# A change to a kernel

A Trainium2 kernel in raw Bass. Each change is traced through the code before it is run; then its result is given, and at the end why.

## The inputs

From the reference program:

~~~python
D_MODEL = 1024
BATCH = 1
SEQ = 512
DEPTH = 2
GRID_W = 64
CTX_LEN = 256
HEAD_DIM = 64
MIX_HEADS = D_MODEL // HEAD_DIM
A_Q_HEADS = MIX_HEADS // 2
A_KV_HEADS = A_Q_HEADS // 4
B_Q_HEADS = MIX_HEADS - A_Q_HEADS
B_KV_HEADS = B_Q_HEADS // 4
WINDOW = 128
BLOCK = 128
NA_ROWS = 8
NA_COLS = 16
NA_QCOLS = 16
NA_KCOLS = NA_QCOLS + NA_COLS
C_HEADS = D_MODEL // (2 * HEAD_DIM)
C_V_DIM = 2 * HEAD_DIM
D_FF = 4 * D_MODEL
ROPE_THETA = 10000.0
EPS = 1e-6
A_QW = A_Q_HEADS * HEAD_DIM
A_KVW = A_KV_HEADS * HEAD_DIM
B_QW = B_Q_HEADS * HEAD_DIM
B_KVW = B_KV_HEADS * HEAD_DIM
EVEN_WIDTHS = (A_QW, A_KVW, A_KVW, B_QW, B_KVW, B_KVW)
EVEN_IN = A_QW + 2 * A_KVW + B_QW + 2 * B_KVW
EVEN_OUT = A_QW + B_QW
C_QKW = C_HEADS * 2 * HEAD_DIM
C_VW = C_HEADS * C_V_DIM
ODD_IN = 2 * C_QKW + C_VW
CONV_CH = D_MODEL // 4
CONV_WIDTH = 31
ATT_WIDTH = 3 * D_MODEL // 8
N_ATT_HEADS = ATT_WIDTH // HEAD_DIM
DILATION_PAIRS = ((128, 1), (512, 4), (2048, 16))
ATT_BLOCK = 128
N_MOD = 6
def setup_inputs(seed=0):
    out = dict(first_inputs(seed))
    for name, value in second_inputs(seed + 1).items():
        if name != "x":
            out[name + "_2"] = value
    return out
def setup_inputs(seed=0):
    import zlib
    import numpy as np
    out = dict(_drawn_inputs(seed))
    spreads = {}
    factors = {'norm1_g': 5.637,
     'a_sink': 8.0,
     'b_rpb': 8.0,
     'lam_q1': 8.0,
     'lam_k1': 3.196,
     'lam_q2': 3.333,
     'subln_g': 6.189,
     'norm1_w_2': 3.652,
     'conv_a_b_2': 8.0,
     'ln_a_w_2': 21.166,
     'ln_a_b_2': 52.612,
     'lb_gamma_2': 5.688,
     'rec_norm_w_2': 6.145,
     'norm2_w_2': 6.507}
    for name, (base, spread) in spreads.items():
        noise = np.random.default_rng([zlib.crc32(name.encode()), seed]).standard_normal(out[name].shape)
        drawn = base * np.exp(spread * noise) if base else spread * noise
        out[name] = jnp.asarray(drawn.astype(out[name].dtype))
    for name, factor in factors.items():
        out[name] = (out[name] * factor).astype(out[name].dtype)
    return out
~~~

## The kernel

This version passes the check below. Parts that the changes do not touch are left out, as marked.

~~~python
import math
from contextlib import ExitStack
import numpy as np
import concourse.bass as bass
from concourse import mybir
F32 = mybir.dt.float32
I32 = mybir.dt.int32
ALU = mybir.AluOpType
ACT = mybir.ActivationFunctionType
AX_X = mybir.AxisListType.X
P = 128
D = 1024
KT = D // P
S = 512
# ... lines 15 to 57 left out
    def add(kind, layer, groups=(), **more):
# ... lines 59 to 62 left out
    for layer in range(2):
# ... lines 64 to 88 left out
    for layer in (2, 3):
# ... lines 90 to 175 left out
def build(nc, a, out):
    PHASES, CHUNKS = plan()
    with ExitStack() as ctx:
        def sb(name, shape, dt=F32):
            return ctx.enter_context(nc.sbuf_tensor(name, shape, dt))
        def sem(name):
            return ctx.enter_context(nc.semaphore(name))
        ps = ctx.enter_context(nc.psum_tensor("ps", [P, 8, 512], F32))
        psf = ps[:, :, :].rearrange("p b n -> p (b n)")
# ... lines 185 to 206 left out
        small = sb("small", [P, 64])
# ... lines 208 to 234 left out
        SUBT = carve(P)
# ... lines 236 to 290 left out
        def own_values(hx):
            return ps[:, SO_BANK[hx], :].rearrange("p (t v) -> p t v", t=4)[:, :, 64 * hx:64 * hx + 64]
# ... lines 293 to 348 left out
        o_ready = sem("o_ready")
        y_ready = sem("y_ready")
        yt_ready = sem("yt_ready")
# ... lines 352 to 381 left out
        root_scale = sem("root_scale")
# ... lines 383 to 387 left out
        o_squares = sem("o_squares")
        o_inv = sem("o_inv")
# ... lines 390 to 478 left out
        def phase_index(kind, layer, nth=0):
# ... lines 480 to 554 left out
        def y_target(layer, pair):
            its = value_items(layer)
            kind, h, n = (its[pair] if layer == 1 else its[2 * pair])[:3]
# ... lines 558 to 574 left out
        O_BANK, Y_BANK = 6, 7
# ... lines 576 to 583 left out
                sp.dma_start(aring[:, k % ARING, :], a[f"ada{layer}"][nb]).then_inc(ada_arrived[k % ARING], 16)
            load(csil[:, 0, :], a["cond"][:, 0, :], cond_in)
            load(csil[:, 1, :], a["cond"][:, 1, :], cond_in)
            load(adab[:], a["ada_b"], cond_in)
            for k in range(ARING):
                first_mod(k)
            for kt in range(KT):
                load(X[:, kt, :], a["xT"][kt], x_in)
            load(ident[:], a["ident"])
            load(gvec[:], a["norm_g"])
            load(fin_g[:], a["fin_g"])
            def chunk(c):
                name, nb, k0, nk = CHUNKS[c]
                if c >= RING:
                    sp.wait_ge(chunk_done, c - RING + 1)
                sp.dma_start(ring[:, c % RING, 0:nk, :], a[name][nb, :, k0:k0 + nk, :]).then_inc(w_arrived[c % RING], 16)
            for c in range(RING):
                chunk(c)
            for k in range(ARING, mod_base[1] + ARING):
                first_mod(k)
            for c in range(RING, len(CHUNKS)):
                chunk(c)
            for kt in range(KT):
                sp.wait_ge(out_ready, kt + 1)
                sp.dma_start(out[kt], H[:, kt, 0:S]).then_inc(out_stored, 16)
            sp.wait_ge(out_stored, 16 * KT)
        @block.tensor
        def _(pe):
            def attention(layer):
                its, vals = ATT[layer], value_items(layer)
                base, vbase, p2, ybase = att_base[layer], val_base[layer], pt2_base[layer], yt_base[layer]
                pb, pt, yt = buffers(layer)
                per = 2 if layer == 1 else 1
                seconds = [sum(key_tiles(v) > 4 for v in vals[:j + 1]) for j in range(len(vals))]
                def scores(i):
                    q, ks, _ = pieces(layer, its[i])
                    if i >= 2:
                        pe.wait_ge(probs_ready, base + i - 1)
                    for k, off_ in ks:
                        n = 1
                        for d in k.shape[1:]:
                            n *= d
                        mm = nc.tensor.matmul(s_slot(i)[:, off_:off_ + n], q, k, start=True, stop=True)
                    mm.then_inc(scores_ready, 1)
                def turn(j):
                    nt = key_tiles(vals[j])
                    if layer == 1:
                        pe.wait_ge(probs_mixed, j + 1)
                    else:
                        pe.wait_ge(probs_ready, base + j + 1)
                    if j >= 1:
                        pe.wait_ge(pt_copied_act, vbase + j)
                        if seconds[j - 1]:
                            pe.wait_ge(pt_copied_dve, p2 + seconds[j - 1])
                    for t in range(nt):
                        src = pb[:, 2 * (j % 2) if layer == 1 else j % 2, t * P:(t + 1) * P]
                        mm = nc.tensor.transpose(ps[:, PT_BANK[t // 4], (t % 4) * P:(t % 4 + 1) * P], src, ident[:, :])
                    mm.then_inc(pt_ready, 1)
                def values(j):
                    nt = key_tiles(vals[j])
                    vt = pieces(layer, vals[j] if layer != 1 else vals[j])[2]
# ... lines 645 to 652 stand in the diff
                    mm.then_inc(o_ready, 1)
                def turn_y(y):
                    pe.wait_ge(y_ready, vbase + (y + 1) * (1 if layer == 1 else 2))
                    if y >= 1:
                        pe.wait_ge(yt_taken, ybase + y)
# ... lines 658 to 673 stand in the diff
                nt = cols // P
                if g.n >= NSLOT:
                    pe.wait_ge(group_freed[g.slot], g.freed_before)
                pe.wait_ge(sq_summed, (KT - 2) * (n + 1))
                for t in range(nt):
                    nc.tensor.matmul(slot[:, t:t + 1], ACC[:, t * P:(t + 1) * P], ones[:, 0:1], start=t == 0, stop=False,
                                     skip_group_check=True)
                if i == double:
                    pe.wait_ge(sqg_summed, KT - 2)
                    for t in range(nt):
                        nc.tensor.matmul(slot[:, 8 + t:9 + t], ACCG[:, t * P:(t + 1) * P], ones[:, 0:1], start=False, stop=False,
                                         skip_group_check=True)
                    pe.wait_ge(sqg_ready, KT)
                    for t in range(nt):
                        nc.tensor.matmul(slot[:, 8 + t:9 + t], SQG[:, 1, t * P:(t + 1) * P], ones[:, 0:1], start=False, stop=True,
                                         skip_group_check=True)
                pe.wait_ge(sq_ready, KT * (n + 1))
                for t in range(nt):
                    mm = nc.tensor.matmul(slot[:, t:t + 1], SQ[:, 1, t * P:(t + 1) * P], ones[:, 0:1], start=False, stop=True,
                                          skip_group_check=True)
                mm.then_inc(stats_ready, 1)
                pe.wait_ge(stats_inv, n + 1)
                for t in range(nt):
                    mm = nc.tensor.matmul(slot[:, t * P:(t + 1) * P], roots[:, 1, t:t + 1].broadcast_to([P, P]), ident[:, :],
                                          start=True, stop=True)
                if i == double:
                    for t in range(nt):
                        mm = nc.tensor.matmul(slot[:, 512 + t * P:512 + (t + 1) * P], roots[:, 3, t:t + 1].broadcast_to([P, P]), ident[:, :],
                                              start=True, stop=True)
                mm.then_inc(rstd_spread, 1)
            def conv(i):
                n = conv_phases.index(i)
                pe.wait_ge(conv_ready, 2 * n + 2)
                for b in range(2):
                    mm = nc.tensor.matmul(ps[:, 0, :], ones4[:], AC[:, b, :], start=b == 0, stop=b == 1)
                mm.then_inc(ln_mean, 1)
                pe.wait_ge(ln_step, n + 1)
                for b in range(2):
                    mm = nc.tensor.matmul(ps[:, 1, :], ones4[:], AQ[:, b, :], start=b == 0, stop=b == 1)
                mm.then_inc(ln_mean, 1)
            def scan(i):
                n = scan_phases.index(i)
                for b in range(3):
                    blk = 3 * n + b
                    for d in range(2):
                        pe.wait_ge(unit_ready, 2 * blk + d + 1)
                        for hx in range(2):
                            rows = slice(64 * hx, 64 * hx + 64)
                            for j in range(d, 4):
                                r = pair_index(blk, d, hx, j)
                                if r >= 2:
                                    pe.wait_ge(pair_taken, r - 1)
                                for t in (range(j, 4) if d == 0 else range(j)):
                                    lhs, rhs = KF[rows, d, j * P:(j + 1) * P], QF[rows, d, t * P:(t + 1) * P]
                                    if t == j:
                                        lhs, rhs = KS[rows, j * P:(j + 1) * P], QR[rows, b, t * P:(t + 1) * P]
                                    x = {(2, 0): 0, (3, 1): 1, (3, 0): 2, (1, 3): 4, (0, 2): 3, (0, 3): 5}.get((t, j))
                                    if x is not None:
                                        rhs = QX[rows, x, :]
                                    mm = nc.tensor.matmul(ps[:, r % 2, t * P:(t + 1) * P], lhs, rhs, start=True, stop=True)
                                mm.then_inc(pair_ready, 1)
                        for li in range(7):
# ... lines 736 to 739 left out
                            for t in range(4):
                                mm = nc.tensor.matmul(ps[:, 2 + v % 2, t * P:(t + 1) * P], WL[:, 7 * d + li, t * P:(t + 1) * P],
# ... lines 742 to 749 left out
                        for hx in range(2):
# ... lines 751 to 753 left out
                            for t in range(4):
                                for j in range(4):
                                    mm = nc.tensor.matmul(ps[:, SO_BANK[hx], t * P:(t + 1) * P], AM[:, hx, j, t * P:(t + 1) * P],
# ... lines 757 to 759 left out
            def turn_rec(blk):
# ... lines 761 to 763 left out
                for t in range(4):
                    mm = nc.tensor.transpose(ps[:, 5, t * P:(t + 1) * P], SO[:, t, :], ident[:, :])
# ... lines 766 to 768 left out
            for i, ph in enumerate(PHASES):
# ... lines 770 to 772 left out
                elif kind == "linear":
                    for g in ph["groups"]:
                        product(pe, g)
                elif kind == "attention":
                    attention(layer)
                elif kind == "conv":
                    conv(i)
                elif kind == "scan":
# ... lines 781 to 783 left out
        def _(act):
            chain = Chain(act, act_chain)
            def take(g):
# ... lines 787 to 793 left out
                if role == "rope_q":
                    nc.scalar.activation(QT[:, j, 0:g.cols], slot[:, 0:g.cols], ACT.Copy, scale=0.125).then_inc(freed, 1)
                    act.drain().then_inc(rope_in, 1)
                elif role == "rope_k":
                    nc.scalar.activation(KTT[:, j, 0:T], slot[:, 0:T], ACT.Copy).then_inc(freed, 1)
                    act.drain().then_inc(rope_in, 1)
                elif role == "va":
                    nc.scalar.activation(V0[:, 0:6, :], slot[:, 0:768].rearrange("p (t v) -> p t v", t=6), ACT.Copy).then_inc(freed, 1)
                elif role == "vbt":
                    grid = slot[:, 0:S].rearrange("p (r c) -> p r c", c=GRID)
                    for m, c0 in enumerate((0, 8, 24, 32)):
                        nc.scalar.activation(VBT[:, m * 256:(m + 1) * 256].rearrange("p (r c) -> p r c", c=32), grid[:, :, c0:c0 + 32], ACT.Copy)
                    nc.scalar.activation(VBT[:, 1024:1280], slot[:, S:T], ACT.Copy).then_inc(freed, 1)
                    act.drain().then_inc(vbt_ready, 1)
                elif role == "vb":
                    n = 8 if j == 0 else 2
                    nc.scalar.activation(V0[:, 6 + 8 * j:6 + 8 * j + n, :], slot[:, 0:n * P].rearrange("p (t v) -> p t v", t=n), ACT.Copy).then_inc(freed, 1)
                elif role == "relu":
                    nc.scalar.activation(HID1[:, j, 0:g.cols], slot[:, 0:g.cols], ACT.Relu).then_inc(freed, 1)
                    act.drain().then_inc(relu_ready, 1)
                elif role == "gate_a":
                    nc.scalar.activation(SGA[:, j, :], slot[:, 0:S], ACT.Sigmoid).then_inc(freed, 1)
                    act.drain().then_inc(sig_ready, 1)
                elif role == "q2":
                    nc.scalar.activation(Q2[0:64, j, :], slot[0:64, 0:S], ACT.Copy, scale=0.125)
                    nc.scalar.activation(X[64:P, 2 * j:2 * j + 2, S:T], slot[64:P, 0:S].rearrange("p (a t) -> p a t", a=2), ACT.Copy,
                                         scale=0.125).then_inc(freed, 1)
                elif role == "v2":
                    nc.scalar.activation(V2[:, :, j * P:(j + 1) * P], slot[:, 0:S].rearrange("p (t v) -> p t v", t=4), ACT.Copy).then_inc(freed, 1)
                elif role in ("silu_q", "silu_g"):
                    dst = QR if role == "silu_q" else GR
                    nc.scalar.activation(dst[:, j, :], slot[:, 0:S], ACT.Silu).then_inc(freed, 1)
                elif role == "z":
                    nc.scalar.activation(LF[:, j, :], slot[:, 0:S], ACT.Sigmoid)
                    nc.scalar.activation(KR[:, j, :], slot[:, 0:S], ACT.Sigmoid, scale=-1.0).then_inc(freed, 1)
                    act.drain().then_inc(z_ready, 1)
                elif role.startswith("ffn"):
                    n = ffn_groups.index(g)
                    blk = j if role == "ffn_gate" else NB2 + j
                    u = (UG if role == "ffn_gate" else UV)[:, j % 2, :]
                    if n >= 4:
                        act.wait_ge(hid_ready, n // 2 - 1)
                    nc.scalar.activation(u, slot[:, 0:S], ACT.Copy, scale=CFW[:, blk, 1:2]).then_inc(conv_first, 1)
                    if role == "ffn_val" and j >= 1:
                        gelu(n // 2 - 1)
                    if role == "ffn_val" and j == NB2 - 1:
                        gelu(n // 2)
            def gelu(n):
                act.wait_ge(conv_out, 2 * n + 1)
                if n >= 2:
                    act.wait_ge(hid_ready, n - 1)
                nc.scalar.activation(GL[:, n % 2, :], UG[:, n % 2, :], ACT.Gelu).then_inc(gelu_ready, 1)
            def attention(layer):
                its, vals = ATT[layer], value_items(layer)
                base, vbase, ybase = att_base[layer], val_base[layer], yt_base[layer]
                pb, pt, yt = buffers(layer)
                per = 2 if layer == 1 else 1
                def probs(i):
                    item = its[i]
                    n = key_tiles(item) * P
                    act.wait_ge(max_ready, base + i + 1)
                    if layer != 1 and i >= 2:
                        act.wait_ge(pt_ready, vbase + i - 1)
                    if layer == 1 and i >= 4:
                        act.wait_ge(pt_ready, vbase + i // 2 - 1)
                    if item[0] in ("a", "ca"):
                        nc.scalar.activation(small[:, 8 + i % 4:9 + i % 4], SINK[:, item[1]:item[1] + 1], ACT.Exp,
                                             bias=small[:, i % 4:i % 4 + 1])
                    nc.scalar.activation(pb[:, i % 4 if layer == 1 else i % 2, 0:n], s_slot(i)[:, 0:n], ACT.Exp, bias=small[:, i % 4:i % 4 + 1],
                                         accum_out=small[:, 4 + i % 4:5 + i % 4]).then_inc(probs_ready, 1)
                def copy_pt(j):
                    n = min(key_tiles(vals[j]), 4) * P
                    act.wait_ge(pt_ready, vbase + j + 1)
# ... lines 867 to 899 stand in the diff
                    act.wait_ge(sq_summed, (KT - 2) * n + j - 2)
                nc.scalar.activation(dst[:, 0:cols], X[:, j, 0:cols], ACT.Square).then_inc(sq_ready, 1)
                if norm_phases[n] == double:
                    dst = ACCG if j == 0 else SQG[:, j % 2, :]
                    if j >= 3:
                        act.wait_ge(sqg_summed, j - 2)
                    nc.scalar.activation(dst, X[:, j, 0:S], ACT.Square, scale=fin_g[:, 0, j:j + 1]).then_inc(sqg_ready, 1)
            def norm(i, ph):
                n = norm_phases.index(i)
                g = ph["groups"][0]
                slot = psf[:, g.slot * 1024:(g.slot + 1) * 1024]
                cols, nt = ph["cols"], ph["cols"] // P
                nc.scalar.activation(roots[:, 0, KT - 1:KT], small[:, 40:41], ACT.Sqrt)
                act.wait_ge(stats_ready, n + 1)
                nc.scalar.activation(roots[:, 0, 0:nt], slot[:, 0:nt], ACT.Sqrt, bias=small[:, 40:41]).then_inc(stats_root, 1)
                if i == double:
                    act.wait_ge(mean_ready, 1)
                    nc.scalar.activation(roots[:, 2, 0:nt], roots[:, 2, 0:nt], ACT.Sqrt, bias=small[:, 40:41]).then_inc(mean_root, 1)
                if ph["kind"] == "final":
                    return
                layer = ph["layer"]
                for kt in range(KT):
                    for lo, hi, s in ranges(cols):
                        act.wait_ge(scaled_ready, KT * n + kt + 1)
                        x = nc.scalar.activation(H[:, kt, lo:hi], H[:, kt, lo:hi], ACT.Identity,
                                                 bias=mod[:, layer, (SH1 if ph["which"] == 1 else SH2) + kt, s:s + 1])
                    x.then_inc(h_ready, 1)
            def conv(i):
                n = conv_phases.index(i)
                for b in range(2):
                    act.wait_ge(ln_x, 3 * n + 1)
                    nc.scalar.activation(AQ[:, b, :], AC[:, b, :], ACT.Square)
                act.drain().then_inc(ln_step, 1)
                act.wait_ge(ln_mean, 2 * n + 2)
                nc.scalar.activation(R[:, 0:S], ps[:, 1, :], ACT.Sqrt, bias=small[:, 40:41]).then_inc(ln_root, 1)
                for b in range(2):
                    act.wait_ge(ln_x, 3 * n + 2 + b)
                    nc.scalar.activation(H[:, b, 0:S], AC[:, b, :], ACT.Silu, scale=CAV[:, b, 1:2], bias=CAV[:, b, 2:3])
            def fetch_mod(k):
                layer, nb, _ = mod_items[k]
                if k >= ARING:
                    act.wait_ge(ada_used, k - ARING + 1)
                act.dma_start(aring[:, k % ARING, :], a[f"ada{layer}"][nb]).then_inc(ada_arrived[k % ARING], 16)
            def fetch_mods(share):
                for k in share:
                    if k + ARING < len(mod_items):
                        fetch_mod(k + ARING)
            def logarithms(n):
                for b in range(6):
                    act.wait_ge(gate_clamped, 6 * n + b + 1)
                    nc.scalar.activation(LF[:, b, :], LF[:, b, :], ACT.Ln)
                    nc.scalar.activation(LTMP[:, b, :], LTMP[:, b, :], ACT.Ln).then_inc(log_ready, 1)
            def scan(i):
                n = scan_phases.index(i)
                def decays(u):
                    if u >= 6:
                        return
                    d = u % 2
                    act.wait_ge(diff_ready, 6 * n + u + 1)
                    nc.scalar.activation(WL[:, 7 * d:7 * d + 7, :], WL[:, 7 * d:7 * d + 7, :], ACT.Exp)
                    nc.scalar.activation(QF[:, d, :], QF[:, d, :], ACT.Exp)
                    nc.scalar.activation(KF[:, d, :], KF[:, d, :], ACT.Exp)
                    nc.scalar.activation(ET[:, 3 * d:3 * d + 3], ET[:, 3 * d:3 * d + 3], ACT.Exp).then_inc(decay_ready, 1)
                decays(0)
                for u in range(6):
                    blk, d = 3 * n + u // 2, u % 2
                    decays(u + 1)
                    for hx in range(2):
                        hh = 2 * blk + hx
                        for j in range(d, 4):
# ... lines 970 to 974 left out
                            nc.scalar.activation(AM[:, hx, j, lo:hi], ps[:, r % 2, lo:hi], ACT.Copy).then_inc(pair_taken, 1)
                    if d == 0:
                        continue
                    for hx in range(2):
# ... lines 979 to 982 left out
                        nc.scalar.activation(SQR[:, hx, :].rearrange("p (t v) -> p t v", t=4), own_values(hx), ACT.Square, scale=0.125).then_inc(sosq_ready, 1)
# ... lines 984 to 990 left out
            for i, ph in enumerate(PHASES):
# ... lines 992 to 1007 left out
                elif kind == "linear":
# ... lines 1009 to 1018 left out
                elif kind == "attention":
                    attention(layer)
                elif kind == "conv":
                    conv(i)
                elif kind == "scan":
# ... lines 1024 to 1026 left out
        def _(dve):
# ... lines 1028 to 1032 left out
            def take(g):
# ... lines 1034 to 1072 left out
                elif role == "plain_k":
# ... lines 1074 to 1076 left out
                elif role == "v1":
                    nc.vector.tensor_copy(V1[:, :, j * P:(j + 1) * P], slot[:, 0:768].rearrange("p (t v) -> p t v", t=6)).then_inc(freed, 1)
                elif role == "k2":
                    nc.vector.tensor_copy(K2[:, j, :], slot[:, 0:S]).then_inc(freed, 1)
                elif role == "vr":
                    nc.vector.tensor_copy(VR[:, :, j * P:(j + 1) * P], slot[:, 0:S].rearrange("p (t v) -> p t v", t=4)).then_inc(freed, 1)
                elif role == "val_a":
# ... lines 1084 to 1086 left out
                elif role == "residual":
# ... lines 1088 to 1095 left out
            def attention(layer):
                its, vals = ATT[layer], value_items(layer)
                base, vbase, ybase = att_base[layer], val_base[layer], yt_base[layer]
                pb, pt, yt = buffers(layer)
                per = 2 if layer == 1 else 1
                def maxima(i):
                    item = its[i]
                    n = key_tiles(item) * P
                    dve.wait_ge(scores_ready, base + i + 1)
                    s = s_slot(i)
                    if item[0] == "a":
                        q = item[2]
                        masks = []
                        if q > 0:
                            masks.append((C, 0))
                        if q < 3:
                            masks.append((C + P if q == 0 else 512, 1))
                        for off_, m in masks:
                            chain(nc.vector.tensor_tensor(s[:, off_:off_ + P], s[:, off_:off_ + P], WIN[:, m, :], ALU.add))
                    if item[0] == "b":
                        v = (0, 1, 1, 2)[item[2]]
                        chain(nc.vector.tensor_tensor(s[:, 0:256], s[:, 0:256], BM[:, item[1], v, :], ALU.add))
                    if item[0] == "e":
                        o = 384 - P * item[2]
                        chain(nc.vector.tensor_tensor(s[:, 0:512], s[:, 0:512], BIAS[:, item[1], o:o + 512], ALU.add))
                    nm = small[:, i % 4:i % 4 + 1]
                    if item[0] in ("a", "ca"):
                        chain(nc.vector.tensor_reduce(small[:, 48 + i % 8:49 + i % 8], s[:, 0:n], AX_X, ALU.max))
                        nc.vector.tensor_scalar(nm, small[:, 48 + i % 8:49 + i % 8], SINK[:, item[1]:item[1] + 1], -1.0, ALU.max, ALU.mult).then_inc(max_ready, 1)
                    else:
                        nc.vector.tensor_reduce(nm, s[:, 0:n], AX_X, ALU.max, negate=True).then_inc(max_ready, 1)
                def inverse(i):
                    item = its[i]
                    dve.wait_ge(probs_ready, base + i + 1)
                    l = small[:, 4 + i % 4:5 + i % 4]
                    inv = small[:, 12 + i % 4:13 + i % 4]
                    if item[0] in ("a", "ca"):
                        chain(nc.vector.tensor_tensor(l, l, small[:, 8 + i % 4:9 + i % 4], ALU.add))
                    if layer == 1 and i % 2:
                        chain(nc.vector.reciprocal(inv, l))
                        i0 = i - 1
                        nc.vector.scalar_tensor_tensor(out=inv, in0=inv, scalar=LAMS[:, 7:8], in1=small[:, 4 + i0 % 4:5 + i0 % 4],
                                                       op0=ALU.mult, op1=ALU.mult).then_inc(inv_ready, 1)
                    else:
                        nc.vector.reciprocal(inv, l).then_inc(inv_ready, 1)
                def mix(j):
                    dve.wait_ge(inv_ready, base + 2 * j + 2)
                    n = 6 * P
                    i1 = 2 * j + 1
                    nc.vector.scalar_tensor_tensor(out=pb[:, 2 * (j % 2), 0:n], in0=pb[:, 2 * (j % 2) + 1, 0:n],
                                                   scalar=small[:, 12 + i1 % 4:13 + i1 % 4], in1=pb[:, 2 * (j % 2), 0:n],
                                                   op0=ALU.mult, op1=ALU.add).then_inc(probs_mixed, 1)
                    i0 = 2 * j
                    nc.vector.tensor_scalar(small[:, 28 + j % 4:29 + j % 4], small[:, 12 + i0 % 4:13 + i0 % 4], P ** -0.5, None,
                                            ALU.mult).then_inc(root_scale, 1)
                def copy_pt(j):
                    n = key_tiles(vals[j])
                    if n <= 4:
                        return
                    dve.wait_ge(pt_ready, vbase + j + 1)
                    if j >= 2:
                        dve.wait_ge(o_ready, vbase + j - 1)
                    nc.vector.tensor_copy(pt[:, j % 2, 512:n * P], ps[:, PT_BANK[1], 0:(n - 4) * P]).then_inc(pt_copied_dve, 1)
                def take_y(y):
                    dve.wait_ge(yt_ready, ybase + y + 1)
                    src = ps[:, Y_BANK, (y % 2) * P:(y % 2 + 1) * P]
                    dst = y_target(layer, y)
                    if layer == 1:
                        nc.vector.tensor_scalar(dst, src, SUBG, 1.0 - LAM_INIT, ALU.mult, ALU.mult).then_inc(yt_taken, 1)
                    else:
                        if len(dst.shape) == 3:
                            src = src.rearrange("p (r c) -> p r c", c=16)
# ... lines 1168 to 1187 stand in the diff
                    dve.wait_ge(ada_arrived[k % ARING], 16 * (k // ARING + 1))
                    for c in reversed(range(w)):
                        wt = aring[:, k % ARING, :]
                        if c == 1:
                            x = nc.vector.tensor_tensor_reduce(JUNK[:], wt, csil[:, 1, :], 1.0, adab[:, layer, nb:nb + 1],
                                                               ALU.mult, ALU.add, mod[:, layer, nb, 1:2])
                            x.then_inc(ada_first, 1)
                            firsts[0] += 1
                            dve.wait_ge(ada_first, firsts[0])
                        else:
                            nc.vector.tensor_tensor_reduce(wt, wt, csil[:, 0, :], 1.0, adab[:, layer, nb:nb + 1],
                                                           ALU.mult, ALU.add, mod[:, layer, nb, 0:1]).then_inc(ada_used, 1)
            firsts = [0]
            def norm(i, ph):
                n = norm_phases.index(i)
                g = ph["groups"][0]
                slot = psf[:, g.slot * 1024:(g.slot + 1) * 1024]
                final = ph["kind"] == "final"
                cols, nt = ph["cols"], ph["cols"] // P
                layer, which = ph["layer"], ph["which"] - 1
                def inverse():
                    dve.wait_ge(stats_root, n + 1)
                    if i != double:
                        nc.vector.reciprocal(roots[:, 1, 0:nt], roots[:, 0, 0:nt]).then_inc(stats_inv, 1)
                        return
                    chain(nc.vector.reciprocal(roots[:, 3, 0:nt], roots[:, 0, 0:nt]))
                    chain(nc.vector.tensor_tensor(roots[:, 2, 0:nt], slot[:, 8:8 + nt], roots[:, 3, 0:nt], ALU.mult))
                    nc.vector.tensor_tensor(roots[:, 2, 0:nt], roots[:, 2, 0:nt], roots[:, 3, 0:nt], ALU.mult).then_inc(mean_ready, 1)
                    dve.wait_ge(mean_root, 1)
                    chain(nc.vector.reciprocal(roots[:, 1, 0:nt], roots[:, 2, 0:nt]))
                    nc.vector.tensor_tensor(roots[:, 1, 0:nt], roots[:, 1, 0:nt], roots[:, 3, 0:nt], ALU.mult).then_inc(stats_inv, 1)
                if i == first0:
                    modulate(mod_share(0, 0, 2))
                    inverse()
                    modulate(mod_share(0, 1, 2))
                if not final:
                    o = (SC1, SC2)[which]
                    dve.wait_ge(ada_used, mod_base[i])
                    for s_ in range(2 if cols == T else 1):
                        chain(nc.vector.scalar_tensor_tensor(out=gs[:, layer, which, :, s_], in0=mod[:, layer, o:o + KT, s_], scalar=1.0,
                                                             in1=gvec[:, layer, which, :], op0=ALU.add, op1=ALU.mult))
                    if i == double:
                        chain(nc.vector.tensor_tensor(gs[:, layer, which, :, 0], gs[:, layer, which, :, 0], fin_g[:, 0, :], ALU.mult))
                if i != first0:
                    inverse()
                dve.wait_ge(rstd_spread, n + 1)
                for kt in range(KT):
                    for lo, hi, s_ in ranges(cols):
                        scale = fin_g[:, 1, kt:kt + 1] if final else gs[:, layer, which, kt, s_:s_ + 1]
                        x = nc.vector.scalar_tensor_tensor(out=H[:, kt, lo:hi], in0=X[:, kt, lo:hi], scalar=scale,
                                                           in1=slot[:, lo:hi], op0=ALU.mult, op1=ALU.mult)
                    x.then_inc(out_ready if final else scaled_ready, 1)
                if i == double:
                    for kt in range(KT):
                        nc.vector.scalar_tensor_tensor(out=X[:, kt, 0:S], in0=X[:, kt, 0:S], scalar=fin_g[:, 0, kt:kt + 1],
                                                       in1=slot[:, 512:512 + S], op0=ALU.mult, op1=ALU.mult)
                dve.drain().then_inc(group_freed[g.slot], 1)
            def lam1():
                for m in range(2):
                    chain(nc.vector.tensor_tensor(LAMV[:, 2 * m, :], LAMV[:, 2 * m, :], LAMV[:, 2 * m + 1, :], ALU.mult))
                    chain(nc.vector.reduce_sum(LAMS[:, m:m + 1], LAMV[:, 2 * m, :], AX_X))
# ... lines 1249 to 1269 left out
            def taps(ts):
                for t in ts:
                    for b in range(2):
# ... lines 1273 to 1279 left out
                        elif b == 1:
# ... lines 1281 to 1289 left out
            def conv(i):
# ... lines 1291 to 1293 left out
                for b in range(2):
                    x = nc.vector.tensor_tensor(AC[:, b, :], AC[:, b, :], ps[:, 0, :], ALU.subtract)
# ... lines 1296 to 1310 left out
            def scan(i):
# ... lines 1312 to 1357 left out
                def merge(blk, d):
                    dve.wait_ge(pair_taken, pair_index(blk, d, 1, 3) + 1)
                    for li, m in enumerate(LEVELS):
# ... lines 1361 to 1366 left out
                        for hx in range(2):
                            dst = diagonal(hx).rearrange("p t (b x m) -> p t x b m", x=2, m=m)[:, :, 1 - d]
                            src = ps[:, 2 + v % 2, :].rearrange("p (t h b m) -> p h t b m", t=4, h=2, m=m)[:, hx]
                            x = nc.vector.copy_predicated(dst, mask, src)
                        x.then_inc(level_taken, 1)
                def sums(blk, hx):
# ... lines 1373 to 1376 left out
                    nc.vector.reduce_sum(small[:, 24 + 4 * hx:28 + 4 * hx], SQR[:, hx, :].rearrange("p (t v) -> p t v", t=4), AX_X).then_inc(sor_ready, 1)
                def output(blk, hx):
# ... lines 1379 to 1382 left out
                    for t in range(4):
                        x = nc.vector.tensor_scalar(SO[:, t, 64 * hx:64 * hx + 64], own_values(hx)[:, t],
                                                    small[:, 36 + 16 * hx + t:37 + 16 * hx + t], None, ALU.mult)
                    x.then_inc(so_taken, 1)
                    dve.drain().then_inc(sy_ready, 1)
                def finish(blk):
                    dve.wait_ge(syt_ready, blk + 1)
                    b = blk % 3
                    nc.vector.scalar_tensor_tensor(out=H[:, 5 + b, 0:S], in0=ps[:, 5, :], scalar=RNW[:, b:b + 1], in1=GR[:, b, :],
# ... lines 1392 to 1413 left out
            nc.vector.memset(small[:, 40:41], EPS)
# ... lines 1415 to 1419 left out
            for i, ph in enumerate(PHASES):
# ... lines 1421 to 1441 left out
                elif kind == "linear":
# ... lines 1443 to 1454 left out
                elif kind == "attention":
                    attention(layer)
                elif kind == "conv":
                    conv(i)
                elif kind == "scan":
# ... lines 1460 to 1462 left out
        def _(pool):
# ... lines 1464 to 1466 left out
            def inverse_root(dst, src):
# ... lines 1468 to 1470 left out
                return nc.gpsimd.tensor_tensor(dst, src, small[:, 44:44 + dst.shape[1]], ALU.pow)
# ... lines 1472 to 1517 left out
            nc.gpsimd.memset(small[:, 44:48], -0.5).then_inc(pool_step, 1)
            steps[0] = 1
            pool.wait_ge(pool_step, 1)
            for i, ph in enumerate(PHASES):
# ... lines 1522 to 1531 left out
                if kind == "linear":
                    for g in ph["groups"]:
# ... lines 1534 to 1538 left out
                        elif g.role == "relu":
# ... lines 1540 to 1543 left out
                        elif g.squared and 0 < g.index < KT - 1:
                            n = square_groups.index(g)
                            add_square(n // KT + 1, g.index, g.cols)
                        elif g.role == "ffn_val":
# ... lines 1548 to 1555 left out
                elif kind == "attention" and layer == 1:
                    for j in range(len(value_items(1))):
                        pool.wait_ge(o_squares, j + 1)
                        v = small[:, 24 + j % 2:25 + j % 2]
                        inverse_root(v, small[:, 20 + j % 2:21 + j % 2]).then_inc(pool_step, 1)
                        steps[0] += 1
                        pool.wait_ge(pool_step, steps[0])
                        nc.gpsimd.tensor_scalar(v, v, small[:, 28 + j % 4:29 + j % 4], P ** 0.5, ALU.mult, ALU.mult).then_inc(o_inv, 1)
                elif kind == "scan":
# ... lines 1565 to 1581 left out
                    def roots(blk, level):
                        pool.wait_ge(query_ready, level)
                        for hx in range(2):
# ... lines 1585 to 1588 left out
                            inverse_root(small[:, 36 + 16 * hx:40 + 16 * hx], small[:, 24 + 4 * hx:28 + 4 * hx]).then_inc(so_inv, 1)
# ... lines 1590 to 1628 left out
    for layer in range(2):
# ... lines 1630 to 1659 left out
~~~

## The check

Each version is built for the chip and then run in the instruction-level simulator with its race detector on. The run must end, and the outputs must be finite and agree with the reference within bounds. A version can fail by a data race, a semaphore race, a deadlock, NaN or inf, wrong values, a read of memory that it has not written, or a refusal by the build. The simulator fills memory that was never written with NaN and refuses most reads of bytes that still belong to an earlier tile.

## Change 1, to the kernel above

~~~diff
--- before.py
+++ after.py
@@ -645,8 +645,8 @@
                     pe.wait_ge(pt_copied_act, vbase + j + 1)
                     if nt > 4:
                         pe.wait_ge(pt_copied_dve, p2 + seconds[j])
-                    if j >= 1:
-                        pe.wait_ge(y_ready, vbase + j)
+                    if j >= 2:
+                        pe.wait_ge(y_ready, vbase + j - 1)
                     for t in range(nt):
                         mm = nc.tensor.matmul(ps[:, O_BANK, (j % 2) * P:(j % 2 + 1) * P], pt[:, j % 2, t * P:(t + 1) * P],
                                               vt[t], start=t == 0, stop=t == nt - 1)
@@ -658,16 +658,16 @@
                     nc.tensor.transpose(ps[:, Y_BANK, (y % 2) * P:(y % 2 + 1) * P], yt[:, y % 2, :], ident[:, :]).then_inc(yt_ready, 1)
                 nv = len(vals)
                 ys = {(2 * y + 1 if per == 1 else y): y for y in range(nv if per == 2 else nv // 2)}
-                for j in range(nv + 3):
+                for j in range(nv + 2 + per):
                     if j < nv:
                         for i in range(per * j, per * j + per):
                             scores(i)
+                    if 2 <= j <= nv + 1:
+                        values(j - 2)
+                    if j >= 2 + per and j - 2 - per in ys:
+                        turn_y(ys[j - 2 - per])
                     if 1 <= j <= nv:
                         turn(j - 1)
-                    if 2 <= j <= nv + 1:
-                        values(j - 2)
-                    if j >= 3 and j - 3 in ys:
-                        turn_y(ys[j - 3])
             def norm(i, g, cols):
                 n = norm_phases.index(i)
                 slot = psf[:, g.slot * 1024:(g.slot + 1) * 1024]
@@ -867,33 +867,45 @@
                     if j >= 2:
                         act.wait_ge(o_ready, vbase + j - 1)
                     nc.scalar.activation(pt[:, j % 2, 0:n], ps[:, PT_BANK[0], 0:n], ACT.Copy).then_inc(pt_copied_act, 1)
+                def square_o(j):
+                    act.wait_ge(o_ready, vbase + j + 1)
+                    act.wait_ge(root_scale, j + 1)
+                    nc.scalar.activation(SUBT, ps[:, O_BANK, (j % 2) * P:(j % 2 + 1) * P], ACT.Square, scale=small[:, 28 + j % 4:29 + j % 4],
+                                         accum_out=small[:, 20 + j % 2:21 + j % 2]).then_inc(o_squares, 1)
+                def scale_o(j):
+                    if j >= 2:
+                        act.wait_ge(yt_ready, ybase + j - 1)
+                    act.wait_ge(o_inv, j + 1)
+                    nc.scalar.activation(yt[:, j % 2, :], ps[:, O_BANK, (j % 2) * P:(j % 2 + 1) * P], ACT.Copy,
+                                         scale=small[:, 24 + j % 2:25 + j % 2]).then_inc(y_ready, 1)
                 def take_o(j):
                     act.wait_ge(o_ready, vbase + j + 1)
-                    pair = j if layer == 1 else j // 2
-                    if layer == 1:
-                        if pair >= 2:
-                            act.wait_ge(yt_ready, ybase + pair - 1)
-                        o = ps[:, O_BANK, (j % 2) * P:(j % 2 + 1) * P]
-                        act.wait_ge(root_scale, j + 1)
-                        nc.scalar.activation(SUBT, o, ACT.Square, scale=small[:, 28 + j % 4:29 + j % 4],
-                                             accum_out=small[:, 20 + j % 2:21 + j % 2]).then_inc(o_squares, 1)
-                        act.wait_ge(o_inv, j + 1)
-                        nc.scalar.activation(yt[:, j % 2, :], o, ACT.Copy, scale=small[:, 24 + j % 2:25 + j % 2]).then_inc(y_ready, 1)
-                        return
+                    pair = j // 2
                     act.wait_ge(inv_ready, base + j + 1)
                     if j % 2 == 0 and pair >= 2:
                         act.wait_ge(yt_ready, ybase + pair - 1)
                     nc.scalar.activation(yt[:, pair % 2, 64 * (j % 2):64 * (j % 2) + 64], ps[:, O_BANK, (j % 2) * P + own_half(vals[j]):(j % 2) * P + own_half(vals[j]) + 64],
                                          ACT.Copy, scale=small[:, 12 + j % 4:13 + j % 4]).then_inc(y_ready, 1)
                 nv = len(vals)
+                if layer == 1:
+                    for j in range(nv + 3):
+                        if j >= 3:
+                            scale_o(j - 3)
+                        if j < nv:
+                            probs(2 * j)
+                            probs(2 * j + 1)
+                        if 2 <= j <= nv + 1:
+                            square_o(j - 2)
+                        if 1 <= j <= nv:
+                            copy_pt(j - 1)
+                    return
                 for j in range(nv + 2):
-                    if j < nv:
-                        for i in range(per * j, per * j + per):
-                            probs(i)
+                    if j >= 2:
+                        take_o(j - 2)
                     if 1 <= j <= nv:
                         copy_pt(j - 1)
-                    if j >= 2:
-                        take_o(j - 2)
+                    if j < nv:
+                        probs(j)
             def square(n, j, cols):
                 dst = ACC if j == 0 else SQ[:, j % 2, :]
                 if j >= 3:
@@ -1168,20 +1180,20 @@
                         nc.vector.tensor_copy(dst, src).then_inc(yt_taken, 1)
                 nv = len(vals)
                 ys = {(2 * y + 1 if per == 1 else y): y for y in range(nv if per == 2 else nv // 2)}
-                for j in range(nv + 3):
-                    if j < nv:
-                        for i in range(per * j, per * j + per):
-                            maxima(i)
+                for j in range(nv + 2 + per):
                     if layer == 1 and 1 <= j <= nv:
                         inverse(2 * j - 2)
                         inverse(2 * j - 1)
                         mix(j - 1)
-                    elif 1 <= j <= nv:
+                    if j < nv:
+                        for i in range(per * j, per * j + per):
+                            maxima(i)
+                    if layer != 1 and 1 <= j <= nv:
                         inverse(j - 1)
                     if 1 <= j <= nv:
                         copy_pt(j - 1)
-                    if j >= 3 and j - 3 in ys:
-                        take_y(ys[j - 3])
+                    if j >= 2 + per and j - 2 - per in ys:
+                        take_y(ys[j - 2 - per])
             def modulate(share):
                 for k in share:
                     layer, nb, w = mod_items[k]
~~~

### Trace

1. The hunks in diff order.
 - PE `values(j)`: the wait on `y_ready` loosens from count `vbase + j` (j >= 1) to `vbase + j - 1` (j >= 2). It guards bank 6 (`O_BANK`), half `j % 2`.
 - PE main loop: `nv + 2 + per` trips. `values(j - 2)` and `turn_y` move ahead of `turn(j - 1)`, and `turn_y` lags by `2 + per`. Banks 4 and 5 (by `PT_BANK`, values not printed), 6 and 7.
 - ACT `take_o`: the layer 1 part splits into `square_o` (SUBT, `small` 20+, `o_squares`) and `scale_o` (`yt`, `y_ready`).
 - ACT loops: layer 1 runs scale_o(j-3), two probs, square_o(j-2), copy_pt(j-1). The other layers run take_o(j-2), copy_pt(j-1), probs(j).
 - DVE loop: layer 1 does inverse and mix before maxima. `take_y` lags by `2 + per`.

2. Trip counts. In layer 1, `ys` is {y: y}. The last pair nv-1 needs j = nv+3, and `range(nv + 4)` reaches it. With per = 1, key nv-1 needs j = nv+2, inside `range(nv + 3)`. On ACT, `scale_o(nv-1)` needs j = nv+2, inside `range(nv + 3)`. PE and DVE use the same expression, so every `yt_ready` has its `take_y`. Counts close.

3. Does layer 1 deadlock? Take trip J.
 - PE: scores(2J) and (2J+1) need `probs_ready` from probs(2J-2) and (2J-1), ACT trip J-1. values(J-2) needs copy_pt(J-2), ACT trip J-1, and `y_ready` from scale_o(J-4), also trip J-1. turn_y(J-4) needs that same scale_o(J-4). turn(J-1) needs mix(J-1), DVE trip J.
 - DVE: inverse and mix need probs of ACT trip J-1, then maxima needs scores of PE trip J. No wait points forward.
 - ACT: scale_o(J-3) needs `yt_ready` from turn_y(J-5), PE trip J-1, and `o_inv` after square_o(J-3), ACT trip J-1. probs(2J) needs maxima, DVE trip J. square_o(J-2) needs values(J-2), PE trip J, which stands before turn(J-1). copy_pt(J-1) needs turn(J-1).
 At J = nv+3 only turn_y(nv-1) and take_y(nv-1) remain, fed by scale_o(nv-1) of trip nv+2. No cycle.

4. Does any other layer deadlock? In PE trip J, scores(J) needs probs(J-2), values(J-2) needs copy_pt(J-2) and take_o(J-4), and turn(J-1) needs probs(J-1), ACT trip J-1. ACT take_o(J-2) needs values(J-2) of PE trip J and inverse(J-2) of DVE trip J-1. copy_pt(J-1) needs turn(J-1). probs(J) needs maxima(J), first in DVE trip J. turn_y at trip J needs `(y + 1) * 2` = J-2 increments, the last from take_o(J-3), ACT trip J-1. It closes.

5. Small columns in layer 1.
 - Column 20 + j%2: square_o(j) overwrites what the pool read for j-2. ACT ran scale_o(j-2), with `act.wait_ge(o_inv, j - 1)` in effect, one trip earlier.
 - Column 24 + j%2: the pool writes it for j only after `o_squares` j+1, and square_o(j) follows scale_o(j-2) on ACT.
 - Column 28 + j%4: mix(j+4) comes after `probs_ready` of ACT trip j+4, behind scale_o(j+1), so both readers for j are done.
 - Column 4 + i%4: probs(2J) overwrites the sum for item 2J-4. mix and both inverses for it precede maxima(2J) on DVE, whose `max_ready` probs awaits.
 These close.

6. Buffers `yt`, `pt` and `pb`. scale_o(j) rewrites `yt` slot j%2 after `yt_ready` ybase+j-1, which is turn_y(j-2). copy_pt(j) waits `o_ready` vbase+j-1, values(j-2). probs(i) for i >= 4 waits for turn(i//2 - 2), which followed the mix of that slot. They close.

7. Bytes in bank 6. values(j) overwrites half j%2, last read by scale_o(j-2) (or take_o(j-2)). `pe.wait_ge(y_ready, vbase + j - 1)` counts exactly j-1 extractions, 0 to j-2. For j = 0 and 1 neither half holds an unread result of this phase. At byte level the looser wait is enough. `start=True` in one half clears written-bits of the whole bank, but the other half's group has already finished and is only read, and data are kept. Values stay right.

8. Is the bank still exclusive? The Trainium skill's PSUM page says a TensorE write and a ScalarE read of one bank and quadrant at the same time collide even at disjoint columns, and that the guard must go by bank. Both halves lie in bank 6 over all 128 partitions. The old wait `vbase + j` gave that exclusion. What replaces it?
 In layers other than 1, values(j) waits `pt_copied_act` vbase+j+1, incremented by copy_pt(j) in ACT trip j+1. That trip issues take_o(j-1) before copy_pt(j). ScalarE's queue is strict FIFO by the skill's PSUM page. FIFO issue alone says little of completion, yet the bank-6 read precedes another activation whose completion is awaited. The kernel depends on the same relation at `q2`, where only the second activation increments `freed`. This case is ordered, on that footing.

9. The same question for layer 1, with j = 1. ACT trip 2: probs(4), probs(5), square_o(0), copy_pt(1). ACT trip 3: scale_o(0) first. PE trip 3: scores(6), scores(7), values(1).
 - values(1) waits `pt_copied_act` vbase+2 (copy_pt(1), trip 2) and `pt_copied_dve`. With j < 2 it has no `y_ready` wait. scores(7) needs `probs_ready` base+6, met by probs(5), trip 2.
 - scale_o(0) waits only `o_inv` 1, which the pool raises after square_o(0).
 - So square_o(0) is before values(1), but scale_o(0) stands behind copy_pt(1) and nothing links it to values(1) either way. It reads `ps[:, O_BANK, 0:P]` while the matmuls may write `ps[:, O_BANK, P:2*P]`.

10. Could some chain order a middle pair, j = 3? values(3), PE trip 5, needs copy_pt(3) of ACT trip 4 and `y_ready` vbase+2, i.e. scale_o(1). scale_o(2), ACT trip 5, needs `yt_ready` ybase+1, turn_y(0) of PE trip 4, and `o_inv` 3 from square_o(2). Neither includes the other. The scores issued in PE trip 5 depend on probs of trip 4, before scale_o(2). At the tail, values(nv-1) and scale_o(nv-2) are in the same relation. The overlap repeats throughout layer 1: six short matmuls released by copy_pt, against one activation released by three pool instructions.

11. Bank 7 for comparison: turn_y(y) keeps `pe.wait_ge(yt_taken, ybase + y)`, so every earlier DVE read is finished. Banks for the transposes keep the full `pt_copied_act, vbase + j` wait. Only bank 6 has lost its guard, and only in layer 1.

12. Weighing: no cycle, no stale bytes, no illegal operand (Square and Copy keep their operands). The fault met first is the unordered pair scale_o(j-1), an ACT read, and values(j), a PE write, in bank 6, starting at j = 1 of layer 1. Bytes are disjoint, so the failure rests on the bank rule, which the check counts among races. The forecast is a PSUM bank conflict. The remaining doubt is whether the detector pairs disjoint columns.

Verdict before the run: it fails with a data race (chance of passing: 30 in 100).

### Result

The version failed with a data race.

~~~text
PsumBankConflict: PSUM bank conflict (core 0): Activation READ(ps) and the earlier PE WRITE(ps) both use PSUM bank 6, partitions 0-31, and nothing orders them: the earlier instruction is PE instruction #2952 and engine Activation is only synchronized with PE instructions through #2942.
Prior Instruction I-4807 :  PE Matmult out=[dt.float32@ps_set+3200:[[4096, 128], [1, 128]]] in=[dt.float32@arena_set+17536:[[27500, 128], [1, 128]], dt.float32@arena_set+22912:[[27500, 128], [1, 128]]] start_tensor_calc=False stop_tensor_calc=True tile_size=(128, 128) tile_position=(0, 0)  update:S[o_ready]++1
Current Instruction I-12130 : ACT Activation wait:S[o_inv]>=1 out=[dt.float32@arena_set+23040:[[27500, 128], [1, 128]]] in=[dt.float32@ps_set+3072:[[4096, 128], [1, 128]], 0, dt.float32@small_set+24:[[64, 128], [1, 1]], 0] func=ActivationFunctionType.Copy  update:S[y_ready]++1
~~~

## Trying a fix

Step 9 already found this fault. PE #2952 writes at `ps_set+3200`, column 128 of bank 6, as `values(1)`; the Activation that waits for `o_inv` 1 reads from +3072 as `scale_o(0)`. Layer 1 needs the full `y_ready` count back; elsewhere `take_o(j-1)` precedes the awaited `copy_pt(j)`, so the loosened wait may stay.

~~~diff
--- before.py
+++ after.py
@@ -646,5 +646,7 @@
                     if nt > 4:
                         pe.wait_ge(pt_copied_dve, p2 + seconds[j])
-                    if j >= 2:
+                    if layer == 1 and j >= 1:
+                        pe.wait_ge(y_ready, vbase + j)
+                    elif j >= 2:
                         pe.wait_ge(y_ready, vbase + j - 1)
                     for t in range(nt):
~~~

In layer 1 `values(j)` now waits for `scale_o(j-1)`, and `square_o(j-1)` precedes that on ACT, so bank 6 is exclusive. PE trip J needs the head of ACT trip J, which needs only `turn_y(J-5)` and `square_o(J-3)` from trip J-1, so no cycle arises. The other layers still rest on ScalarE order behind `pt_copied_act`. A fault hidden later in the run is the main risk; the printed buffers and counts close. Chance of passing: 87 in 100.

The patched version passed the check.

The run confirms that the full count in layer 1 removes the bank 6 conflict without a deadlock, and the check also passes with the looser wait in the other layers; the patched version was not run on a chip. The patch cures the fault. It gives up the loosened wait in layer 1, so `values(j)` cannot overlap `scale_o(j - 1)`, and keeps the reordered loops of PE, ACT and DVE.

## Why change 1 failed

The deciding rule is the one on the Trainium skill's PSUM page: guard by bank and quadrant, not by address. Before the change, `if j >= 1` with `vbase + j` made every `values(j)` from j = 1 on wait for the extraction of `j - 1`, so no read of bank 6 was left open.

A chip would be harmed whenever the two overlap: the page gives `PSUM_COLLISION`, status 1004 and wrong data for the reader, even at disjoint columns.

The trace in hindsight. The forecast of a PSUM bank conflict was right. Step 9 decided it, with step 8's rule that the guard must go by bank; step 7 held that the bytes are safe. The result settles step 12's doubt "whether the detector pairs disjoint columns": it does. Step 8's finding that the other layers are ordered by ACT's queue and the awaited `copy_pt` agrees with the check, since the patched version keeps the looser wait there and passes. Steps 3 and 4, no deadlock, fit the passing run, which keeps the reordered loops with the stricter wait in layer 1.

To carry over. When a wait before a TensorE write into one half of a PSUM bank is relaxed by one because the halves alternate, check that every ScalarE or VectorE access to the other half is still ordered with it, above all if the same change moves that access behind the copy that releases the write.
